# A change to a kernel

A Trainium2 kernel in raw Bass. Each change is traced through the code before it is run; then its result is given, and at the end why.

## The inputs

From the reference program:

~~~python
D_MODEL = 1024
BATCH = 1
SEQ = 256
DEPTH = 2
N_BRANCH = 4
MIX_W = 256
SGU_GROUPS = 4
SGU_CHUNK = 128
N_Q_HEADS = 4
N_KV_HEADS = 2
HEAD_DIM = 64
WINDOW = 128
ROT_DIM = HEAD_DIM // 4
ROPE_THETA = 500000.0
SHORT_CONV = 3
CONFORMER_CONV = 31
N_GROUPS = 4
EXPERTS_PER_GROUP = 4
N_EXPERTS = N_GROUPS * EXPERTS_PER_GROUP
TOP_K = 2
D_EXPERT = 256
EPS = 1e-6
IN_WIDTHS = (MIX_W, MIX_W,
             N_Q_HEADS * HEAD_DIM, N_KV_HEADS * HEAD_DIM, N_KV_HEADS * HEAD_DIM,
             MIX_W, MIX_W, MIX_W,
             MIX_W, MIX_W)
D_IN = sum(IN_WIDTHS)
kernel_name = 'hybrid_gated_branches_hier_moe'
_drawn_inputs = setup_inputs
def setup_inputs(seed: int = 0) -> dict:
    key = jax.random.key(seed)
    ks = jax.random.split(key, 32)
    L = DEPTH
    f32 = jnp.float32
    def nrm(k, shape, scale):
        return jax.random.normal(k, shape, dtype=f32) * scale
    def gain(k, shape):
        return 1.0 + nrm(k, shape, 0.02)
    return {
        'x': nrm(ks[0], (BATCH, SEQ, D_MODEL), 1.0),
        'positions': jnp.broadcast_to(jnp.arange(SEQ, dtype=jnp.int32)[None], (BATCH, SEQ)),
        'norm1_g': gain(ks[1], (L, D_MODEL)),
        'w_in': nrm(ks[2], (L, D_MODEL, D_IN), D_MODEL ** -0.5),
        'sgu_ln_g': gain(ks[3], (L, MIX_W)),
        'sgu_ln_b': nrm(ks[4], (L, MIX_W), 0.02),
        'sgu_w': nrm(ks[5], (L, SGU_GROUPS, SGU_CHUNK, SGU_CHUNK), SGU_CHUNK ** -0.5),
        'sgu_b': gain(ks[6], (L, SGU_GROUPS, SGU_CHUNK)),
        'q_norm_g': gain(ks[7], (L, HEAD_DIM)),
        'k_norm_g': gain(ks[8], (L, HEAD_DIM)),
        'sinks': nrm(ks[9], (L, N_Q_HEADS), 0.5),
        'conv3_w': nrm(ks[10], (L, SHORT_CONV, MIX_W), SHORT_CONV ** -0.5),
        'conv31_w': nrm(ks[11], (L, CONFORMER_CONV, MIX_W), CONFORMER_CONV ** -0.5),
        'conv31_b': nrm(ks[12], (L, MIX_W), 0.02),
        'cnorm_g': gain(ks[13], (L, MIX_W)),
        'cnorm_b': nrm(ks[14], (L, MIX_W), 0.02),
        'w_branch': nrm(ks[15], (L, N_BRANCH, MIX_W, D_MODEL), MIX_W ** -0.5),
        'w_gate': nrm(ks[16], (L, D_MODEL, N_BRANCH * D_MODEL), D_MODEL ** -0.5),
        'b_gate': nrm(ks[17], (L, N_BRANCH * D_MODEL), 0.02),
        'w_o': nrm(ks[18], (L, D_MODEL, D_MODEL), D_MODEL ** -0.5),
        'norm2_g': gain(ks[19], (L, D_MODEL)),
        'w_group': nrm(ks[20], (L, D_MODEL, N_GROUPS), D_MODEL ** -0.5),
        'b_group': nrm(ks[21], (L, N_GROUPS), 0.01),
        'w_expert': nrm(ks[22], (L, D_MODEL, N_EXPERTS), D_MODEL ** -0.5),
        'b_expert': nrm(ks[23], (L, N_EXPERTS), 0.01),
        'w_e_gate': nrm(ks[24], (L, N_EXPERTS, D_MODEL, D_EXPERT), D_MODEL ** -0.5),
        'w_e_up': nrm(ks[25], (L, N_EXPERTS, D_MODEL, D_EXPERT), D_MODEL ** -0.5),
        'w_e_down': nrm(ks[26], (L, N_EXPERTS, D_EXPERT, D_MODEL), D_EXPERT ** -0.5),
    }
def setup_inputs(seed=0):
    import zlib
    import numpy as np
    out = dict(_drawn_inputs(seed))
    spreads = {}
    factors = {'sgu_ln_g': 20.708,
     'sgu_ln_b': 13.836,
     'q_norm_g': 4.017,
     'k_norm_g': 6.623,
     'sinks': 69.518,
     'cnorm_g': 12.097,
     'cnorm_b': 12.986,
     'b_gate': 3.25,
     'b_group': 90.123,
     'b_expert': 20.924,
     'sgu_b': 5.951,
     'norm2_g': 3.518}
    for name, (base, spread) in spreads.items():
        noise = np.random.default_rng([zlib.crc32(name.encode()), seed]).standard_normal(out[name].shape)
        drawn = base * np.exp(spread * noise) if base else spread * noise
        out[name] = __import__('jax').numpy.asarray(drawn.astype(out[name].dtype))
    for name, factor in factors.items():
        out[name] = (out[name] * factor).astype(out[name].dtype)
    return out
~~~

## The kernel

This version passes the check below. Parts that the changes do not touch are left out, as marked.

~~~python
from contextlib import ExitStack
import numpy as np
import concourse.bass as bass
from concourse import mybir
F32 = mybir.dt.float32
F32R = mybir.dt.float32r
I32 = mybir.dt.int32
ALU = mybir.AluOpType
ACT = mybir.ActivationFunctionType
AX = mybir.AxisListType.X
P = 128
EPS = 1e-6
ROPE_THETA = 500000.0
NEG = -1.0e30
RAW = 4
PART = 4
UNIT = 2048
DMAS = 2
def trunk(nc, x_in, positions, norm1_g, w_in, sgu_ln_g, sgu_ln_b, sgu_w, sgu_b, q_norm_g, k_norm_g, sinks,
          conv3_w, conv31_w, conv31_b, cnorm_g, cnorm_b, w_branch, w_gate, b_gate, w_o,
          norm2_g, w_group, b_group, w_expert, b_expert, w_e_gate, w_e_up, w_e_down, out):
    DEPTH, D, D_IN = w_in.shape
    SEQ = x_in.shape[1]
    T = SEQ // P
    KT = D // P
    NBR, MIX = w_branch.shape[1], w_branch.shape[2]
    CT = MIX // P
    GS = sgu_w.shape[1]
    HD = q_norm_g.shape[1]
    NQ = sinks.shape[1]
    NKV = (D_IN - 7 * MIX - NQ * HD) // (2 * HD)
    NH = NQ + NKV
    ROT = HD // 4
    HALF = ROT // 2
    K3, K31 = conv3_w.shape[1], conv31_w.shape[1]
    NG = w_group.shape[2]
    NE = w_expert.shape[2]
    EPG = NE // NG
    F = w_e_gate.shape[3]
    FT = F // P
    NR = NG + NE
# ... lines 42 to 48 left out
    NA, NM = len(units_a), len(units_m)
    assert all(n % r == 0 for n in (NA, NM) for r in (RAW, PART))
    G0, Y0, O0 = 10, 26, 30
    GA = 6
    AHEAD = PART - 1
    def width(n, moe):
        kind, _, h = ("gu", 0, 0) if moe else units_a[n]
        return UNIT // 2 if kind == "in_last" or (kind == "out" and h == 1) else UNIT
    class At:
        def __init__(self, l, passes, moe):
            self.l, self.passes, self.moe = l, passes, moe
        def unit(self, n):
            return (self.l + 1) * NA + self.passes * NM + n if self.moe else self.l * NA + self.passes * NM + n
        def ring(self, n):
            return self.unit(n) + 1
        def slot(self, n, ring):
            return n % ring
        def landed(self, n):
            layers = self.l + 1 if self.moe else self.l
            return 16 * DMAS * (layers * (NA // RAW) + self.passes * (NM // RAW) + n // RAW + 1)
    with ExitStack() as ctx:
        def sb(name, shape, dt=F32):
            return ctx.enter_context(nc.sbuf_tensor(name, shape, dt))
        def sem(name):
            return ctx.enter_context(nc.semaphore(name))
# ... lines 74 to 79 left out
        xn = sb("xn", [P, T, KT, P])
# ... lines 81 to 88 left out
        bx = sb("bx", [P, CT, K3 - 1 + SEQ])
# ... lines 90 to 94 left out
        g2 = sb("g2", [P, KT])
# ... lines 96 to 102 left out
        NROW = K31 + 3 + K3
# ... lines 104 to 125 left out
        ssq = sb("ssq", [P, T])
        rstd = sb("rstd", [P, T])
        v_mu = sb("v_mu", [P, T])
# ... lines 129 to 135 left out
        def take(n):
            at_small[0] += n
            return small[:, at_small[0] - n:at_small[0]]
# ... lines 139 to 142 left out
        cwf = take(NG * 16).rearrange("p (g m) -> p g m", g=NG)
        cwt = take(2 * NG * EPG).rearrange("p (q e) -> p q e", e=EPG)
# ... lines 145 to 148 left out
        tab = sb("tab", [P, 3, 8], I32)
# ... lines 150 to 158 left out
        xg = flat_g[:, 0:4096].rearrange("p (k s) -> p k s", k=KT)
# ... lines 160 to 182 left out
        bank = [ctx.enter_context(nc.psum_tensor(f"bank{i}", [P, 512], F32)) for i in range(8)]
# ... lines 184 to 187 left out
        x_loaded, pos_loaded = sem("x_loaded"), sem("pos_loaded")
# ... lines 189 to 195 left out
        def S(name):
            if name not in names:
                names[name] = sem(name)
            return names[name]
        DVE_STEPS = 159
        class Steps:
            def __init__(self, eng, s):
                self.eng, self.s, self.n = eng, s, 0
                self.base = 0
            def at(self, base):
                self.base, self.n = base, 0
            def do(self, ins):
                ins.then_inc(self.s, 1)
                self.n += 1
                self.eng.wait_ge(self.s, self.base + self.n)
            def mark(self, ins):
                ins.then_inc(self.s, 1)
                self.n += 1
                return self.n
            def upto(self, n):
                self.eng.wait_ge(self.s, self.base + n)
        block = ctx.enter_context(nc.Block())
        @block.sync
        def _(sp):
            sp.dma_start(posi[:, :], positions[0].rearrange("(t p) -> p t", p=P),
                         allow_slow_non_contiguous=True).then_inc(pos_loaded, 16)
            for t in range(T):
                sp.dma_start(x[:, t, :], x_in[0, P * t:P * t + P, :]).then_inc(x_loaded, 16)
            def norm_gains(l):
                sp.dma_start(g1[:, :], norm1_g[l].rearrange("(p c) -> p c", c=KT)).then_inc(par_g, 16)
# ... lines 226 to 241 left out
            def row(w, l):
                return w[l].unsqueeze(0).to_broadcast([P, w.shape[1]])
            def router_parameters(l):
                sp.dma_start(wr[:, :, 0:NG], w_group[l].rearrange("(p c) e -> p c e", c=KT)).then_inc(par_r, 16)
                sp.dma_start(wr[:, :, NG:NR], w_expert[l].rearrange("(p c) e -> p c e", c=KT)).then_inc(par_r, 16)
                sp.dma_start(rb[0:NG, :], b_group[l].unsqueeze(1)).then_inc(par_r, 16)
                sp.dma_start(rb[NG:NR, :], b_expert[l].unsqueeze(1)).then_inc(par_r, 16)
                sp.dma_start(g2[:, :], norm2_g[l].rearrange("(p c) -> p c", c=KT)).then_inc(par_r, 16)
            def load(at, n, kind, i, h, l, e=None, table=False):
                slot = at.slot(n, RAW)
                sp.wait_ge(split_done, at.ring(n))
                if table:
                    sp.wait_ge(S("tab_ready"), l + 1)
                dst = raw[:, slot, :]
                for j in range(DMAS):
# ... lines 257 to 286 left out
            def first_units(at, l):
                for n in range(AHEAD):
                    load(at, n, *units_a[n], l)
# ... lines 290 to 294 left out
            with sp.Fori(0, DEPTH) as l:
# ... lines 296 to 304 left out
                with sp.Fori(NG - 1, npass) as p:
                    g = sp.value_load(tab[0:1, 0, bass.ds(p, 1)], min_val=0, max_val=NG - 1)
                    at = At(l, before + p, True)
                    for n, (kind, i, h) in enumerate(units_m):
                        load(at, n, kind, i, h, l, g * EPG + i)
                nxt = (l + 1) % DEPTH
                first_units(At(l + 1, before + npass, False), nxt)
                sp.wait_ge(S("x_mid"), 4 * (l + 1))
                norm_gains(nxt)
                mixer_parameters(nxt)
                sp.wait_ge(S("gp_hi"), before + l + 1)
                router_parameters(nxt)
            for t in range(T):
                sp.wait_ge(S("x_out"), 2 * T * DEPTH + 2 * t + 2)
                sp.dma_start(out[0, P * t:P * t + P, :], x[:, t, :]).then_inc(stored, 16)
            sp.wait_ge(par_a, 16 * 14 * (DEPTH + 1))
            sp.wait_ge(par_g, 16 * (DEPTH + 1))
            sp.wait_ge(par_r, 16 * 5 * (DEPTH + 1))
            sp.wait_ge(stored, 16 * T)
        @block.gpsimd
        def _(pool):
            k = [0]
            def step(ins):
                ins.then_inc(pool_consts, 1)
                k[0] += 1
                pool.wait_ge(pool_consts, k[0])
# ... lines 331 to 367 left out
            for half in range(2):
# ... lines 369 to 375 left out
                g.memset(mhalf[:, :], -0.5).then_inc(consts, 1)
            def power(ready, n, dst, src, width, done, l):
                pool.wait_ge(S(ready), l + 1)
                g.tensor_tensor(dst, src, mhalf[:, 0:width], ALU.pow).then_inc(S(done), 1)
            pool.wait_ge(consts, 2)
            with pool.Fori(0, DEPTH) as l:
                power("n1_ms", 0, rstd[:, :], ssq[:, :], T, "n1_rs", l)
                power("v_ms", 0, v_rs[:, :], v_ss[:, :], T, "v_rs_done", l)
                power("qk_ms", 0, qkrs[:, :], qkss[:, :], T * NH, "qk_rs", l)
                power("n2_ms", 0, rstd[:, :], ssq[:, :], T, "n2_rs", l)
            pool.drain()
        @block.scalar
        def _(act):
            a = nc.scalar
            def hi(at, n):
                slot = at.slot(n, RAW)
                act.wait_ge(landed[slot], at.landed(n))
                act.wait_ge(unit_used, at.ring(n))
                w = width(n, at.moe)
                a.activation(w_hi[:, at.slot(n, PART), 0:w], raw[:, slot, 0:w], ACT.Copy).then_inc(hi_done, 1)
            def used(at, n):
                act.wait_ge(unit_used, at.unit(n) + PART + 1)
            def scale_rows(l, n, t):
                act.wait_ge(S(n + "_rs"), l + 1)
                a.activation(xn[:, t, :, :], x[:, t, :].rearrange("q (p c) -> q c p", c=KT), ACT.Identity,
                             scale=rstd[:, t:t + 1]).then_inc(S(n + "_xa"), 1)
            act.wait_ge(S("angles"), 1)
            a.activation(cos_sin[:, :, :, :], rope[:, 0, 0:2, 0:2, :], ACT.Sin).then_inc(S("rope_ready"), 1)
            act.wait_ge(x_loaded, 16 * T)
            for n in range(AHEAD):
                hi(At(0, 0, False), n)
            act.wait_ge(S("tab_zero"), 1)
            with act.Fori(0, DEPTH) as l:
                before = act.value_load(tab[0:1, 0, 7:8], min_val=0, max_val=DEPTH * (NG + 1))
                at = At(l, before, False)
                for t in range(T):
                    act.wait_ge(S("x_out"), 2 * T * l + 2 * t + 2)
                    a.activation(xn[:, t, :, :].rearrange("p k s -> p (k s)"), x[:, t, :], ACT.Square,
                                 accum_out=ssq[:, t:t + 1]).then_inc(S("n1_ssq"), 1)
                scale_rows(l, "n1", 0)
                act.wait_ge(par_g, 16 * (l + 1))
                for k in range(KT):
# ... lines 418 to 448 left out
                def gate(b):
                    used(at, G0 + 2 * b + 1)
                    for t in range(T):
                        if b == 6 and t == 0:
                            act.wait_ge(S("o_done"), l + 1)
                        a.activation(gates[:, b, t, :], bank[(2 * b + t + 1) % 4][:, :],
                                     ACT.Sigmoid).then_inc(S("gates_done"), 1)
# ... lines 456 to 465 left out
                for t in range(T):
                    for h in range(NQ):
                        a.activation(sc[t][:, h, :], sc[t][:, h, :], ACT.Exp, bias=st[:, 1, t, h:h + 1],
                                     accum_out=st[:, 2, t, h:h + 1]).then_inc(S("exp_done"), 1)
                a.activation(st[:, 4, :, :].rearrange("p t h -> p (t h)"), st[:, 3, :, :].rearrange("p t h -> p (t h)"),
                             ACT.Exp).then_inc(S("exp_done"), 1)
# ... lines 472 to 495 left out
                a.activation(d_sig[:, :, :].rearrange("p c s -> p (c s)"), d_acc[:, :, :].rearrange("p c s -> p (c s)"),
                             ACT.Square).then_inc(S("dsq_done"), 1)
                hi(at, 27)
                gate(6)
# ... lines 500 to 523 left out
                for t in range(T):
                    act.wait_ge(S("x_mid"), 4 * l + 2 * t + 2)
                    a.activation(xn[:, t, :, :].rearrange("p k s -> p (k s)"), x[:, t, :], ACT.Square,
                                 accum_out=ssq[:, t:t + 1]).then_inc(S("n2_ssq"), 1)
                scale_rows(l, "n2", 0)
                act.wait_ge(par_r, 16 * 5 * (l + 1))
                for k in (0, 1, 4, 5):
                    act.wait_ge(S("n2_t"), 4 * l + k // 2 + 1)
                    a.activation(h32[:, k, :], bank[4 + k // 2][:, 256 * (k % 2):256 * (k % 2) + 256], ACT.Identity,
                                 scale=g2[:, k:k + 1]).then_inc(S("h32_act"), 1)
                for t in range(T):
                    if t == 0:
                        act.wait_ge(S("n2_xa"), l + 1)
                    else:
                        act.wait_ge(S("n2_xd"), l + 1)
                    a.activation(xt_hi[:, t, :, :], xn[:, t, :, :], ACT.Copy).then_inc(S("xt_hi_done"), 1)
                hi(at, 2)
                act.wait_ge(S("gd_done"), l + 1)
                a.activation(r4[:, 2, :, :].rearrange("p t g -> p (t g)"), r4[:, 1, :, :].rearrange("p t g -> p (t g)"),
                             ACT.Exp).then_inc(S("ge_done"), 1)
                for k in range(GA):
                    act.wait_ge(S("g_tp"), KT * l + k + 1)
                    a.activation(xg[:, k, :], bank[4 + k % 4][:, :], ACT.Identity,
                                 scale=g2[:, k:k + 1]).then_inc(S("g_act"), 1)
                    if k == 3:
                        act.wait_ge(S("dm_done"), l + 1)
                        a.activation(r1[:, 8, :], r1[:, 7, :], ACT.Exp).then_inc(S("x2_done"), 1)
                act.wait_ge(S("cmf_done"), l + 1)
                a.activation(cmr[:, :, 0:8], cmf[:, :, :], ACT.Copy).then_inc(S("cm_hi_done"), 1)
                act.wait_ge(S("tab_ready"), l + 1)
                act.wait_ge(S("g_dve"), (KT - GA) * (l + 1))
                act.wait_ge(S("g_act"), GA * (l + 1))
                a.activation(g_hi[:, :, :], xg[:, :, 0:P], ACT.Copy).then_inc(S("gp_hi"), 1)
                npass = act.value_load(tab[0:1, 0, 6:7], min_val=NG, max_val=NG + 1)
                with act.Fori(0, npass) as p:
                    tile = act.value_load(tab[0:1, 1, bass.ds(p + 1, 1)], min_val=0, max_val=NG - 1)
                    PP = before + p
                    at = At(l, PP, True)
                    def silu(e):
                        act.wait_ge(unit_used, at.unit((1, 3, 6, 9)[e]) + PART + 1)
                        a.activation(sil[:, e % 2, :], bank[6 + e % 2][:, 0:F], ACT.Silu).then_inc(S("sil_done"), 1)
                    def hidden(e):
                        act.wait_ge(S("hid_tp"), EPG * PP + e + 1)
                        a.activation(hd_hi[:, e % 2, :, :].rearrange("p f s -> p (f s)"), bank[6 + e % 2][:, 0:F],
                                     ACT.Copy).then_inc(S("hd_hi_done"), 1)
# ... lines 569 to 584 left out
                    silu(3)
                    a.activation(g_hi[:, :, :], xg[:, :, bass.ds(tile * P, P)], ACT.Copy).then_inc(S("gp_hi"), 1)
                    ahead = At(l, PP + 1, True)
                    hi(ahead, 0)
                    hidden(3)
                    hi(ahead, 1)
                    for h in range(2):
                        if h == 0:
                            act.wait_ge(S("y_bank"), PP + 1)
                        else:
                            used(at, 11)
                        a.activation(z_hi[:, 512 * h:512 * h + 512], bank[4 + h][:, :], ACT.Copy).then_inc(S("z_hi_done"), 1)
                    hi(ahead, 2)
        @block.vector
        def _(dve):
            v = nc.vector
            step = Steps(dve, dve_step)
            def lo(at, n):
                slot, part = at.slot(n, RAW), at.slot(n, PART)
                dve.wait_ge(hi_done, at.unit(n) + 1)
                w = width(n, at.moe)
                v.tensor_tensor(w_lo[:, part, 0:w], raw[:, slot, 0:w], w_hi[:, part, 0:w].bitcast(F32),
                                ALU.subtract).then_inc(split_done, 1)
            def bc(ap, shape, axis):
                return ap.unsqueeze(axis).to_broadcast(shape)
            v.memset(dpad[:, :, 0:K31 - 1], 0.0).then_inc(split_done, RAW)
            v.memset(bx[:, 0, 0:K3 - 1], 0.0).then_inc(unit_used, PART)
            v.memset(bx[:, 1, 0:K3 - 1], 0.0).then_inc(S("x_out"), 2 * T)
            step.do(v.memset(tab_f[:, :, :], 0.0))
            v.tensor_copy(tab[:, :, :], tab_f[:, :, :]).then_inc(S("tab_zero"), 1)
            dve.wait_ge(pos_loaded, 16)
            ang = rope[:, 0, 0:2, 0:2, :]
            cyc = rope[:, 1, 0:2, 0:2, :]
            posf = ssq
            step.do(v.tensor_copy(posf[:, :], posi[:, :]))
            inv = [float(np.float32(ROPE_THETA ** (-2.0 * j / ROT))) for j in range(HALF)]
            for j in range(HALF):
                step.do(v.tensor_scalar(ang[:, 1, :, j], posf[:, :], inv[j], None, ALU.mult))
            step.do(v.tensor_scalar(cyc[:, 1], ang[:, 1], float(np.float32(1 / (2 * np.pi))), None, ALU.mult))
            step.do(v.tensor_scalar(cyc[:, 0], cyc[:, 1], 0.25, None, ALU.add))
            big = float(1.5 * 2 ** 23)
            step.do(v.tensor_scalar(cyc, cyc, big, None, ALU.add))
            step.do(v.tensor_scalar(cyc, cyc, big, None, ALU.subtract))
            step.do(v.tensor_copy(ang[:, 0], ang[:, 1]))
# ... lines 629 to 639 left out
            n_first = step.n
            def rstd_input(l, n):
                dve.wait_ge(S(n + "_ssq"), T * (l + 1))
                v.tensor_scalar(ssq[:, :], ssq[:, :], 1.0 / D, EPS, ALU.mult, ALU.add).then_inc(S(n + "_ms"), 1)
            def scale_rows(l, n, t):
                dve.wait_ge(S(n + "_rs"), l + 1)
                v.tensor_scalar(xn[:, t, :, :], x[:, t, :].rearrange("q (p c) -> q c p", c=KT), rstd[:, t:t + 1], None,
                                ALU.mult).then_inc(S(n + "_xd"), 1)
            for n in range(AHEAD):
                lo(At(0, 0, False), n)
                if n < 2:
                    dve.wait_ge(pool_consts, 24 + 3 * n)
                    v.tensor_copy(bsel[:, 4 * n:4 * n + 4, :].rearrange("p b s -> p (b s)"),
                                  bsel_f[0:16, 0:512]).then_inc(S("bsel_copied"), 1)
            with dve.Fori(0, DEPTH) as l:
                before = dve.value_load(tab[0:1, 0, 7:8], min_val=0, max_val=DEPTH * (NG + 1))
                step.at(n_first + DVE_STEPS * l)
                at = At(l, before, False)
                rstd_input(l, "n1")
                scale_rows(l, "n1", 1)
                for k in range(KT):
                    dve.wait_ge(S("h_hi_done"), KT * l + 2 * (k // 2) + 2)
# ... lines 662 to 682 left out
                step.do(v.tensor_reduce(v_ss[:, :], v_sq, AX, ALU.add))
                v.tensor_scalar(v_ss[:, :], v_ss[:, :], 1.0 / MIX, EPS, ALU.mult, ALU.add).then_inc(S("v_ms"), 1)
                lo(at, 6)
                dve.wait_ge(S("v_rs_done"), l + 1)
# ... lines 687 to 694 left out
                step.do(v.tensor_reduce(qkss[:, :], qk[:, :, :, :].rearrange("p t h d -> p (t h) d"), AX, ALU.add))
                v.tensor_scalar(qkss[:, :], qkss[:, :], 1.0 / HD, EPS, ALU.mult, ALU.add).then_inc(S("qk_ms"), 1)
                lo(at, 8)
                lo(at, 9)
# ... lines 699 to 719 left out
                lo(at, 11)
                used = lambda n: dve.wait_ge(unit_used, at.unit(n) + PART + 1)
                used(7)
                dve.wait_ge(S("win_act"), 7 * l + 6)
# ... lines 724 to 776 left out
                step.do(v.tensor_tensor(st[:, 3, :, :], bc(snk[:, :], [P, T, NQ], 1), st[:, 0, :, :], ALU.subtract))
                v.tensor_scalar(st[:, 1, :, :], st[:, 0, :, :], -1.0, None, ALU.mult).then_inc(S("mx_done"), 1)
                lo(at, 16)
                lo(at, 17)
# ... lines 781 to 815 left out
                dve.wait_ge(S("dvar_done"), l + 1)
                v.tensor_scalar(dn[0], bank[5][:, 0:SEQ], 1.0 / MIX, EPS, ALU.mult, ALU.add).then_inc(S("dv_done"), 1)
                lo(at, 29)
                dve.wait_ge(S("dr0_done"), l + 1)
# ... lines 820 to 824 left out
                def conformer_low():
                    dve.wait_ge(S("y_hi_done"), 4 * (l + 1))
                    v.tensor_tensor(y_lo[:, 3, :], d_sig[:, :, :].rearrange("p c s -> p (c s)"),
                                    y_hi[:, 3, :].bitcast(F32), ALU.subtract).then_inc(S("y_lo_done"), 1)
                def merge(n):
                    dve.wait_ge(S("gates_done"), 16 * l + 4 * n + 4)
                    def add(i):
                        t, h = i // 2, i % 2
                        dst = merged[:, t, 512 * h:512 * h + 512]
                        dve.wait_ge(S("y_evac"), 16 * l + 4 * n + i + 1)
                        if n > 1:
                            dve.wait_ge(S("m_add"), 12 * l + 4 * (n - 2) + i + 1)
                        v.tensor_tensor(dst, dst, gates[:, 2 * n + h, t, :], ALU.add).then_inc(S("m_add"), 1)
# ... lines 838 to 857 left out
                for q in range(4):
                    dve.wait_ge(S("m_hi_done"), 4 * l + q + 1)
                    v.tensor_tensor(h_lo[:, 2 * q:2 * q + 2, :].rearrange("p k s -> p (k s)"), bank[q][:, :],
                                    h_hi[:, 2 * q:2 * q + 2, :].rearrange("p k s -> p (k s)").bitcast(F32),
                                    ALU.subtract).then_inc(S("m_lo_done"), 1)
                for n in range(31, NA):
                    lo(at, n)
                at_m = At(l, before, True)
                lo(at_m, 0)
                lo(at_m, 1)
                used(NA - 1)
                for i in range(4):
                    xs = x[:, i // 2, 512 * (i % 2):512 * (i % 2) + 512]
                    v.tensor_tensor(xs, bank[4 + i][:, :], xs, ALU.add).then_inc(S("x_mid"), 1)
                at = at_m
                rstd_input(l, "n2")
                scale_rows(l, "n2", 1)
                dve.wait_ge(par_r, 16 * 5 * (l + 1))
                for k in (2, 3, 6, 7):
# ... lines 877 to 884 left out
                dve.wait_ge(S("lt_done"), l + 1)
                v.tensor_scalar(lt[:, :], bank[0][0:NR, 0:SEQ], rb[:, 0:1], None, ALU.add).then_inc(S("lt_sb"), 1)
                dve.wait_ge(S("lg_tp"), l + 1)
                step.do(v.tensor_copy(lg[:, :, :], bank[1][:, 0:T * NR].rearrange("p (t r) -> p t r", t=T)))
# ... lines 889 to 892 left out
                def first_max(dst, val, m, i):
                    step.do(v.tensor_reduce(m, val, AX, ALU.max))
                    step.do(v.tensor_tensor(dst, val, b4(m), ALU.is_equal))
                    step.do(v.tensor_tensor(dst, dst, wi(0), ALU.mult))
                    step.do(v.tensor_reduce(r1[:, i, :], dst, AX, ALU.max))
                    step.do(v.tensor_tensor(dst, dst, b4(r1[:, i, :]), ALU.is_equal))
# ... lines 899 to 920 left out
                for t in range(T):
                    v.tensor_scalar(sel[:, t, :], iota[:, :], r1[:, 17, t:t + 1], None, ALU.is_equal).then_inc(S("sel_done"), 1)
                for t in range(T):
                    v.tensor_scalar(diag[:, t, :], ident[:, :], r1[:, 17, t:t + 1], None, ALU.mult).then_inc(S("diag_done"), 1)
                step.do(v.tensor_tensor(pr, el, bc(goh, [P, T, NG, EPG], 3), ALU.mult))
                ein, oh1, e2, oh2 = r4[:, 4], r4[:, 5], r4[:, 6], r4[:, 7]
# ... lines 927 to 953 left out
                step.do(v.tensor_reduce(tab_f[:, 0, 6:7], cnt[:, 1, :], AX, ALU.add))
                step.do(v.tensor_scalar(tab_f[:, 0, 6:7], tab_f[:, 0, 6:7], float(NG), None, ALU.add))
                step.do(v.tensor_tensor(tab_f[:, 0, 7:8], tab_f[:, 0, 7:8], tab_f[:, 0, 6:7], ALU.add))
                v.tensor_copy(tab[:, :, :], tab_f[:, :, :]).then_inc(S("tab_ready"), 1)
                dve.wait_ge(S("posb_done"), l + 1)
                step.do(v.tensor_copy(posb[:, :], bank[3][:, 0:SEQ]))
                dve.wait_ge(S("cw_done"), l + 1)
                step.do(v.tensor_copy(cwf[:, :, :], bank[0][:, 0:NG * 16].rearrange("p (g n) -> p g n", g=NG)))
                step.do(v.tensor_tensor(cwt[:, :, :].rearrange("p (m g) e -> p g m e", m=2),
                                        cwf[:, :, 0:8].rearrange("p g (m e) -> p g m e", m=2),
                                        cwf[:, :, 8:16].rearrange("p g (m e) -> p g m e", m=2), ALU.add))
                for k in range(GA, KT):
                    if k == KT - 1:
                        dve.wait_ge(S("tab_ready"), l + 1)
                    dve.wait_ge(S("g_tp"), KT * l + k + 1)
                    v.tensor_scalar(xg[:, k, :], bank[4 + k % 4][:, :], g2[:, k:k + 1], None, ALU.mult).then_inc(S("g_dve"), 1)
                assert step.n == DVE_STEPS, ("dve steps of a layer", step.n)
                npass = dve.value_load(tab[0:1, 0, 6:7], min_val=NG, max_val=NG + 1)
                dve.wait_ge(S("gp_hi"), before + l + 1)
                v.tensor_tensor(g_lo[:, :, :], xg[:, :, 0:P], g_hi[:, :, :].bitcast(F32), ALU.subtract).then_inc(S("gp_lo"), 1)
                v.memset(sel_t.bitcast(F32), 0.0).then_inc(S("selt_done"), 1)
                with dve.Fori(0, npass) as p:
                    tile = dve.value_load(tab[0:1, 1, bass.ds(p, 1)], min_val=0, max_val=NG - 1)
                    tile_next = dve.value_load(tab[0:1, 1, bass.ds(p + 1, 1)], min_val=0, max_val=NG - 1)
                    cw = dve.value_load(tab[0:1, 2, bass.ds(p, 1)], min_val=0, max_val=2 * NG - 1)
                    PP = before + p
                    at = At(l, PP, True)
                    cwf2 = cwt.rearrange("p q e -> p (q e)")
                    def hidden(e):
                        dve.wait_ge(S("sil_done"), EPG * PP + e + 1)
                        v.scalar_tensor_tensor(out=hid[:, e % 2, :], in0=sil[:, e % 2, :],
                                               scalar=cwf2[:, bass.ds(cw * EPG + e, 1)], in1=bank[6 + e % 2][:, F:2 * F],
                                               op0=ALU.mult, op1=ALU.mult).then_inc(S("hid_done"), 1)
                    def hidden_lo(e):
                        dve.wait_ge(S("hd_hi_done"), EPG * PP + e + 1)
                        v.tensor_tensor(hd_lo[:, e % 2, :, :].rearrange("p f s -> p (f s)"), bank[6 + e % 2][:, 0:F],
                                        hd_hi[:, e % 2, :, :].rearrange("p f s -> p (f s)").bitcast(F32),
                                        ALU.subtract).then_inc(S("hd_lo_done"), 1)
# ... lines 992 to 1021 left out
                    lo(ahead, 2)
                dve.wait_ge(S("scattered"), before + npass + l + 1)
                for i in range(4):
                    xs = x[:, i // 2, 512 * (i % 2):512 * (i % 2) + 512]
                    v.tensor_tensor(xs, bank[i][:, :], xs, ALU.add).then_inc(S("x_out"), 1)
                dve.wait_ge(S("x_out"), 2 * T * (l + 2))
        @block.tensor
        def _(pe):
            mm = nc.tensor.matmul
            tp = nc.tensor.transpose
            def ready(at, n):
                pe.wait_ge(split_done, at.unit(n) + RAW + 1)
            def three(ps, a2, b2, first, last, shared=False):
                mm(ps, a2[0], b2[0], start=first, stop=False, skip_group_check=shared)
                mm(ps, a2[1], b2[0], start=False, stop=False, skip_group_check=shared)
                return mm(ps, a2[0], b2[1], start=False, stop=last, skip_group_check=shared)
            def parts(at, n, shape, **kw):
                s = at.slot(n, PART)
                return [w[:, s, :].rearrange(shape, **kw) for w in (w_hi, w_lo)]
            def both(pair, *ix):
                return [w[(slice(None),) + ix] for w in pair]
            H = [h_hi, h_lo]
            pe.wait_ge(consts, 2)
            pe.wait_ge(S("tab_zero"), 1)
            with pe.Fori(0, DEPTH) as l:
# ... lines 1047 to 1064 left out
                def tokens(job, b2, k, t, first, last, col=0, n=512, shared=False):
                    return three(bank[job][:, col:col + n], both(H, k, slice(P * t, P * t + P)), b2, first, last, shared)
                def channels(job, wp, k, kk, f, first, last):
                    fb = f % 2
                    return three(bank[job][:, 256 * fb:256 * fb + 256], both(wp, kk, slice(P * f, P * f + P)),
                                 both(H, k), first and fb == 0, last, True)
# ... lines 1071 to 1135 left out
                def score(ps, h, tq, tk):
                    r = slice(HD * (h // 2), HD * (h // 2) + HD)
                    return mm(ps, qk_t[r, tq, P * (h % 2):P * (h % 2) + P], qk_t[r, tk, 2 * P:3 * P], start=True, stop=True)
# ... lines 1139 to 1196 left out
                Y = [y_hi, y_lo]
# ... lines 1198 to 1225 left out
                for j, (_, k0, tiles) in enumerate(units_a[O0:]):
# ... lines 1227 to 1232 left out
                            t, h = i // 2, i % 2
                            last = three(bank[4 + i][:, :], both(H, k, slice(P * t, P * t + P)),
                                         both(wp, c, slice(512 * h, 512 * h + 512)), k == 0, k == KT - 1)
                    last.then_inc(unit_used, 1)
                pe.wait_ge(S("n2_xa"), l + 1)
                pe.wait_ge(S("n2_xd"), l + 1)
                for k in range(KT):
                    for t in range(T):
                        c = 256 * (k % 2) + P * t
                        last = tp(bank[4 + k // 2][:, c:c + P], xn[:, t, k, :], ident[:, :])
                    if k % 2:
                        last.then_inc(S("n2_t"), 1)
# ... lines 1245 to 1261 left out
                pe.wait_ge(S("xt_lo_done"), T * (l + 1))
                for k in range(KT):
                    if k >= 4:
                        pe.wait_ge(S("g_act"), GA * l + k - 4 + 1)
                    for i in range(2 * T):
                        last = mm(bank[4 + k % 4][:, :], (xt_hi, xt_lo)[i % 2][:, i // 2, k, :], sel[:, i // 2, :],
                                  start=i == 0, stop=i == 2 * T - 1)
                    last.then_inc(S("g_tp"), 1)
                    if k == 3:
                        pe.wait_ge(S("diag_done"), T * (l + 1))
# ... lines 1272 to 1276 left out
                        last = mm(bank[0][:, 16 * g:16 * g + 16], sel[:, t, P * g:P * g + P], cmr[:, t, :],
                                  start=t == 0, stop=t == T - 1)
                last.then_inc(S("cw_done"), 1)
                pe.wait_ge(S("g_act"), GA * (l + 1))
                pe.wait_ge(S("g_dve"), (KT - GA) * (l + 1))
                pe.wait_ge(S("tab_ready"), l + 1)
                for i in range(4):
                    mm(bank[i][:, :], bsel[0:4, 4, :], bsel[0:4, 0:4, :].rearrange("p b s -> p (b s)"), start=True, stop=False,
                       skip_group_check=True)
                def scatter():
                    for i in range(4):
                        t, h = i // 2, i % 2
                        for zz in (z_hi, z_lo):
                            last = mm(bank[i][:, :], sel_t[:, P * t:P * t + P], zz[:, 512 * h:512 * h + 512],
                                      start=False, stop=zz is z_lo, skip_group_check=True)
                    last.then_inc(S("scattered"), 1)
                npass = pe.value_load(tab[0:1, 0, 6:7], min_val=NG, max_val=NG + 1)
                with pe.Fori(0, npass) as p:
                    PP = before + p
                    at = At(l, PP, True)
                    pe.wait_ge(S("gp_lo"), PP + l + 1)
                    G = [g_hi, g_lo]
                    HD_ = [hd_hi, hd_lo]
                    def gate_up(e, h, n):
                        ready(at, n)
                        wp = parts(at, n, "p (w c f) -> p w c f", w=2, c=4)
                        for c in range(4):
                            k = 4 * h + c
                            last = three(bank[6 + e % 2][:, :].rearrange("p (w f) -> p w f", w=2), both(G, k),
                                         [w[:, :, c, :] for w in wp], k == 0, k == KT - 1)
                        last.then_inc(unit_used, 1)
                    def hidden_tp(e):
                        pe.wait_ge(S("hid_done"), EPG * PP + e + 1)
                        for f in range(FT):
                            last = tp(bank[6 + e % 2][:, P * f:P * f + P], hid[:, e % 2, P * f:P * f + P], ident[:, :])
                        last.then_inc(S("hid_tp"), 1)
                    def down(e, n):
                        ready(at, n)
                        pe.wait_ge(S("hd_lo_done"), EPG * PP + e + 1)
                        wp = parts(at, n, "p (c m) -> p c m", c=FT)
                        for h in range(2):
                            if e == EPG - 1 and h == 1:
                                last.then_inc(S("y_bank"), 1)
                            for f in range(FT):
                                last = three(bank[4 + h][:, :], both(HD_, e % 2, f), both(wp, f, slice(512 * h, 512 * h + 512)),
                                             e == 0 and f == 0, e == EPG - 1 and f == FT - 1)
                        last.then_inc(unit_used, 1)
# ... lines 1324 to 1340 left out
                    down(3, 11)
                pe.wait_ge(S("selt_done"), before + npass + l + 1)
                scatter()
_INS = ['x', 'positions', 'norm1_g', 'w_in', 'sgu_ln_g', 'sgu_ln_b', 'sgu_w', 'sgu_b', 'q_norm_g', 'k_norm_g', 'sinks',
        'conv3_w', 'conv31_w', 'conv31_b', 'cnorm_g', 'cnorm_b', 'w_branch', 'w_gate', 'b_gate', 'w_o',
        'norm2_g', 'w_group', 'b_group', 'w_expert', 'b_expert', 'w_e_gate', 'w_e_up', 'w_e_down']
def kernel(**inputs):
# ... lines 1348 to 1351 left out
    for name in _INS:
        a = np.ascontiguousarray(inputs[name])
        arrays[f"in_{name}"] = a
        args.append(nc.dram_tensor(f"in_{name}", a.shape, mybir.dt.from_np(a.dtype), kind="ExternalInput").ap())
    args.append(nc.dram_tensor("out_x", inputs["x"].shape, F32, kind="ExternalOutput").ap())
# ... lines 1357 to 1360 left out
~~~

## The check

Each version is built for the chip and then run in the instruction-level simulator with its race detector on. The run must end, and the outputs must be finite and agree with the reference within bounds. A version can fail by a data race, a semaphore race, a deadlock, NaN or inf, wrong values, a read of memory that it has not written, or a refusal by the build. The simulator fills memory that was never written with NaN and refuses most reads of bytes that still belong to an earlier tile. The race detector takes semaphore waits and drains, with what follows from them, as order. Queue order serves between TensorE's matmuls and transposes, except in the row-tile case below; on another engine it does not order a compute instruction's write after an earlier compute instruction's read, whatever the distance. It also counts as data races, when nothing orders them, two engines on one PSUM bank and 32-partition quadrant, reads included; two matmuls from different row tiles of one tiling mode into one bank and quadrant; and two Pool instructions in which different Q7 cores both read or both write the same 16 partitions, the cores being counted from each operand's start partition. A wait on an engine's compute instruction covers its earlier compute instructions. Most reads of SBUF or PSUM bytes last written under another tensor's name are refused, padding included.

## Change 1, to the kernel above

~~~diff
--- before.py
+++ after.py
@@ -49,7 +49,6 @@
     NA, NM = len(units_a), len(units_m)
     assert all(n % r == 0 for n in (NA, NM) for r in (RAW, PART))
     G0, Y0, O0 = 10, 26, 30
-    GA = 6
     AHEAD = PART - 1
     def width(n, moe):
         kind, _, h = ("gu", 0, 0) if moe else units_a[n]
@@ -197,7 +196,7 @@
             if name not in names:
                 names[name] = sem(name)
             return names[name]
-        DVE_STEPS = 159
+        DVE_STEPS = 158
         class Steps:
             def __init__(self, eng, s):
                 self.eng, self.s, self.n = eng, s, 0
@@ -315,7 +314,7 @@
                 sp.wait_ge(S("gp_hi"), before + l + 1)
                 router_parameters(nxt)
             for t in range(T):
-                sp.wait_ge(S("x_out"), 2 * T * DEPTH + 2 * t + 2)
+                sp.wait_ge(S("x_out"), 2 * T * (DEPTH - 1) + 2 * t + 2)
                 sp.dma_start(out[0, P * t:P * t + P, :], x[:, t, :]).then_inc(stored, 16)
             sp.wait_ge(par_a, 16 * 14 * (DEPTH + 1))
             sp.wait_ge(par_g, 16 * (DEPTH + 1))
@@ -378,11 +377,12 @@
                 pool.wait_ge(S(ready), l + 1)
                 g.tensor_tensor(dst, src, mhalf[:, 0:width], ALU.pow).then_inc(S(done), 1)
             pool.wait_ge(consts, 2)
+            power("n1_ms", 0, rstd[:, :], ssq[:, :], T, "n1_rs", 0)
             with pool.Fori(0, DEPTH) as l:
-                power("n1_ms", 0, rstd[:, :], ssq[:, :], T, "n1_rs", l)
                 power("v_ms", 0, v_rs[:, :], v_ss[:, :], T, "v_rs_done", l)
                 power("qk_ms", 0, qkrs[:, :], qkss[:, :], T * NH, "qk_rs", l)
                 power("n2_ms", 0, rstd[:, :], ssq[:, :], T, "n2_rs", l)
+                power("n1_ms", 0, rstd[:, :], ssq[:, :], T, "n1_rs", l + 1)
             pool.drain()
         @block.scalar
         def _(act):
@@ -401,17 +401,18 @@
                              scale=rstd[:, t:t + 1]).then_inc(S(n + "_xa"), 1)
             act.wait_ge(S("angles"), 1)
             a.activation(cos_sin[:, :, :, :], rope[:, 0, 0:2, 0:2, :], ACT.Sin).then_inc(S("rope_ready"), 1)
+            def square(t):
+                a.activation(xn[:, t, :, :].rearrange("p k s -> p (k s)"), x[:, t, :], ACT.Square,
+                             accum_out=ssq[:, t:t + 1]).then_inc(S("n1_ssq"), 1)
             act.wait_ge(x_loaded, 16 * T)
+            for t in range(T):
+                square(t)
             for n in range(AHEAD):
                 hi(At(0, 0, False), n)
             act.wait_ge(S("tab_zero"), 1)
             with act.Fori(0, DEPTH) as l:
                 before = act.value_load(tab[0:1, 0, 7:8], min_val=0, max_val=DEPTH * (NG + 1))
                 at = At(l, before, False)
-                for t in range(T):
-                    act.wait_ge(S("x_out"), 2 * T * l + 2 * t + 2)
-                    a.activation(xn[:, t, :, :].rearrange("p k s -> p (k s)"), x[:, t, :], ACT.Square,
-                                 accum_out=ssq[:, t:t + 1]).then_inc(S("n1_ssq"), 1)
                 scale_rows(l, "n1", 0)
                 act.wait_ge(par_g, 16 * (l + 1))
                 for k in range(KT):
@@ -541,7 +542,7 @@
                 act.wait_ge(S("gd_done"), l + 1)
                 a.activation(r4[:, 2, :, :].rearrange("p t g -> p (t g)"), r4[:, 1, :, :].rearrange("p t g -> p (t g)"),
                              ACT.Exp).then_inc(S("ge_done"), 1)
-                for k in range(GA):
+                for k in range(KT):
                     act.wait_ge(S("g_tp"), KT * l + k + 1)
                     a.activation(xg[:, k, :], bank[4 + k % 4][:, :], ACT.Identity,
                                  scale=g2[:, k:k + 1]).then_inc(S("g_act"), 1)
@@ -551,8 +552,7 @@
                 act.wait_ge(S("cmf_done"), l + 1)
                 a.activation(cmr[:, :, 0:8], cmf[:, :, :], ACT.Copy).then_inc(S("cm_hi_done"), 1)
                 act.wait_ge(S("tab_ready"), l + 1)
-                act.wait_ge(S("g_dve"), (KT - GA) * (l + 1))
-                act.wait_ge(S("g_act"), GA * (l + 1))
+                act.wait_ge(S("g_act"), KT * (l + 1))
                 a.activation(g_hi[:, :, :], xg[:, :, 0:P], ACT.Copy).then_inc(S("gp_hi"), 1)
                 npass = act.value_load(tab[0:1, 0, 6:7], min_val=NG, max_val=NG + 1)
                 with act.Fori(0, npass) as p:
@@ -595,6 +595,9 @@
                             used(at, 11)
                         a.activation(z_hi[:, 512 * h:512 * h + 512], bank[4 + h][:, :], ACT.Copy).then_inc(S("z_hi_done"), 1)
                     hi(ahead, 2)
+                for t in range(T):
+                    act.wait_ge(S("x_out"), 2 * T * l + 2 * t + 2)
+                    square(t)
         @block.vector
         def _(dve):
             v = nc.vector
@@ -609,13 +612,13 @@
                 return ap.unsqueeze(axis).to_broadcast(shape)
             v.memset(dpad[:, :, 0:K31 - 1], 0.0).then_inc(split_done, RAW)
             v.memset(bx[:, 0, 0:K3 - 1], 0.0).then_inc(unit_used, PART)
-            v.memset(bx[:, 1, 0:K3 - 1], 0.0).then_inc(S("x_out"), 2 * T)
+            v.memset(bx[:, 1, 0:K3 - 1], 0.0)
             step.do(v.memset(tab_f[:, :, :], 0.0))
             v.tensor_copy(tab[:, :, :], tab_f[:, :, :]).then_inc(S("tab_zero"), 1)
             dve.wait_ge(pos_loaded, 16)
             ang = rope[:, 0, 0:2, 0:2, :]
             cyc = rope[:, 1, 0:2, 0:2, :]
-            posf = ssq
+            posf = v_mu
             step.do(v.tensor_copy(posf[:, :], posi[:, :]))
             inv = [float(np.float32(ROPE_THETA ** (-2.0 * j / ROT))) for j in range(HALF)]
             for j in range(HALF):
@@ -645,6 +648,14 @@
                 dve.wait_ge(S(n + "_rs"), l + 1)
                 v.tensor_scalar(xn[:, t, :, :], x[:, t, :].rearrange("q (p c) -> q c p", c=KT), rstd[:, t:t + 1], None,
                                 ALU.mult).then_inc(S(n + "_xd"), 1)
+            def rstd_input(l, n):
+                dve.wait_ge(S(n + "_ssq"), T * (l + 1))
+                v.tensor_scalar(ssq[:, :], ssq[:, :], 1.0 / D, EPS, ALU.mult, ALU.add).then_inc(S(n + "_ms"), 1)
+            rstd_input(0, "n1")
+            def scale_rows(l, n, t):
+                dve.wait_ge(S(n + "_rs"), l + 1)
+                v.tensor_scalar(xn[:, t, :, :], x[:, t, :].rearrange("q (p c) -> q c p", c=KT), rstd[:, t:t + 1], None,
+                                ALU.mult).then_inc(S(n + "_xd"), 1)
             for n in range(AHEAD):
                 lo(At(0, 0, False), n)
                 if n < 2:
@@ -655,7 +666,6 @@
                 before = dve.value_load(tab[0:1, 0, 7:8], min_val=0, max_val=DEPTH * (NG + 1))
                 step.at(n_first + DVE_STEPS * l)
                 at = At(l, before, False)
-                rstd_input(l, "n1")
                 scale_rows(l, "n1", 1)
                 for k in range(KT):
                     dve.wait_ge(S("h_hi_done"), KT * l + 2 * (k // 2) + 2)
@@ -865,8 +875,11 @@
                 at_m = At(l, before, True)
                 lo(at_m, 0)
                 lo(at_m, 1)
-                used(NA - 1)
                 for i in range(4):
+                    if i == 0:
+                        dve.wait_ge(S("o_half"), l + 1)
+                    elif i == 2:
+                        used(NA - 1)
                     xs = x[:, i // 2, 512 * (i % 2):512 * (i % 2) + 512]
                     v.tensor_tensor(xs, bank[4 + i][:, :], xs, ALU.add).then_inc(S("x_mid"), 1)
                 at = at_m
@@ -959,19 +972,16 @@
                 step.do(v.tensor_copy(posb[:, :], bank[3][:, 0:SEQ]))
                 dve.wait_ge(S("cw_done"), l + 1)
                 step.do(v.tensor_copy(cwf[:, :, :], bank[0][:, 0:NG * 16].rearrange("p (g n) -> p g n", g=NG)))
-                step.do(v.tensor_tensor(cwt[:, :, :].rearrange("p (m g) e -> p g m e", m=2),
-                                        cwf[:, :, 0:8].rearrange("p g (m e) -> p g m e", m=2),
-                                        cwf[:, :, 8:16].rearrange("p g (m e) -> p g m e", m=2), ALU.add))
-                for k in range(GA, KT):
-                    if k == KT - 1:
-                        dve.wait_ge(S("tab_ready"), l + 1)
-                    dve.wait_ge(S("g_tp"), KT * l + k + 1)
-                    v.tensor_scalar(xg[:, k, :], bank[4 + k % 4][:, :], g2[:, k:k + 1], None, ALU.mult).then_inc(S("g_dve"), 1)
+                v.tensor_tensor(cwt[:, :, :].rearrange("p (m g) e -> p g m e", m=2),
+                                cwf[:, :, 0:8].rearrange("p g (m e) -> p g m e", m=2),
+                                cwf[:, :, 8:16].rearrange("p g (m e) -> p g m e", m=2), ALU.add).then_inc(S("cw_read"), 1)
                 assert step.n == DVE_STEPS, ("dve steps of a layer", step.n)
-                npass = dve.value_load(tab[0:1, 0, 6:7], min_val=NG, max_val=NG + 1)
+                dve.wait_ge(S("cw_read"), l + 1)
+                dve.wait_ge(S("tab_ready"), l + 1)
                 dve.wait_ge(S("gp_hi"), before + l + 1)
                 v.tensor_tensor(g_lo[:, :, :], xg[:, :, 0:P], g_hi[:, :, :].bitcast(F32), ALU.subtract).then_inc(S("gp_lo"), 1)
                 v.memset(sel_t.bitcast(F32), 0.0).then_inc(S("selt_done"), 1)
+                npass = dve.value_load(tab[0:1, 0, 6:7], min_val=NG, max_val=NG + 1)
                 with dve.Fori(0, npass) as p:
                     tile = dve.value_load(tab[0:1, 1, bass.ds(p, 1)], min_val=0, max_val=NG - 1)
                     tile_next = dve.value_load(tab[0:1, 1, bass.ds(p + 1, 1)], min_val=0, max_val=NG - 1)
@@ -1024,7 +1034,7 @@
                 for i in range(4):
                     xs = x[:, i // 2, 512 * (i % 2):512 * (i % 2) + 512]
                     v.tensor_tensor(xs, bank[i][:, :], xs, ALU.add).then_inc(S("x_out"), 1)
-                dve.wait_ge(S("x_out"), 2 * T * (l + 2))
+                rstd_input(l + 1, "n1")
         @block.tensor
         def _(pe):
             mm = nc.tensor.matmul
@@ -1233,6 +1243,8 @@
                             t, h = i // 2, i % 2
                             last = three(bank[4 + i][:, :], both(H, k, slice(P * t, P * t + P)),
                                          both(wp, c, slice(512 * h, 512 * h + 512)), k == 0, k == KT - 1)
+                            if k == KT - 1 and i == 1:
+                                last.then_inc(S("o_half"), 1)
                     last.then_inc(unit_used, 1)
                 pe.wait_ge(S("n2_xa"), l + 1)
                 pe.wait_ge(S("n2_xd"), l + 1)
@@ -1262,7 +1274,7 @@
                 pe.wait_ge(S("xt_lo_done"), T * (l + 1))
                 for k in range(KT):
                     if k >= 4:
-                        pe.wait_ge(S("g_act"), GA * l + k - 4 + 1)
+                        pe.wait_ge(S("g_act"), KT * l + k - 4 + 1)
                     for i in range(2 * T):
                         last = mm(bank[4 + k % 4][:, :], (xt_hi, xt_lo)[i % 2][:, i // 2, k, :], sel[:, i // 2, :],
                                   start=i == 0, stop=i == 2 * T - 1)
@@ -1277,8 +1289,7 @@
                         last = mm(bank[0][:, 16 * g:16 * g + 16], sel[:, t, P * g:P * g + P], cmr[:, t, :],
                                   start=t == 0, stop=t == T - 1)
                 last.then_inc(S("cw_done"), 1)
-                pe.wait_ge(S("g_act"), GA * (l + 1))
-                pe.wait_ge(S("g_dve"), (KT - GA) * (l + 1))
+                pe.wait_ge(S("cw_read"), l + 1)
                 pe.wait_ge(S("tab_ready"), l + 1)
                 for i in range(4):
                     mm(bank[i][:, :], bsel[0:4, 4, :], bsel[0:4, 0:4, :].rearrange("p b s -> p (b s)"), start=True, stop=False,
~~~

### Trace

1. The hunks in order.
- `GA` is removed and `DVE_STEPS` goes from 159 to 158.
- SP's output wait on `x_out` drops by 2T.
- Pool's n1 `power` goes before the loop and to the loop's end with `l + 1`.
- ACT's n1 `square` goes before the loop and to the layer's end; it touches `x`, `xn`, `ssq`, `n1_ssq`.
- ACT evacuates all KT tiles into `xg` from banks 4-7. Waits use `g_act` with KT, and `g_dve` goes.
- The `x_out` pre-increment goes and `posf` becomes `v_mu`.
- `rstd_input(0, "n1")` precedes the DVE loop, and `rstd_input(l + 1, "n1")` ends each layer in place of the `x_out` self-wait.
- DVE's first two `x_mid` adds wait on the new `o_half`; `used(NA - 1)` moves to i = 2.
- The `cwt` add increments `cw_read` instead of being a step. DVE's k = 6, 7 scaling goes and `value_load(npass)` moves.
- PE adds `o_half`, changes its `g_act` counts, and waits `cw_read` before the `bank[0..3]` base matmuls.

2. `x_out` counts, with T = 2 and DEPTH = 2. Its increments are now only the four adds per layer: 4 after l = 0, 8 after l = 1. ACT waits `2 * T * l + 2 * t + 2`: 2, 4, then 6, 8. SP waits 6 for t = 0 and 8 for t = 1. Adds i = 0, 1 write x tile 0 and i = 2, 3 write tile 1, so each value matches its tile.

3. `bx[:, 1]`'s memset lost its increment. Is it then unordered with later users of bx? The next instruction is `step.do(v.memset(tab_f...))`, and DVE waits for it. A wait on a compute instruction covers the engine's earlier compute ones.

4. n1 counts. `n1_ssq` gets 2 before the loop, then 4 and 6. `rstd_input(0)` waits 2; `rstd_input(l + 1)` waits `T * (l + 2)`, which is 4 then 6. `n1_ms` reaches 1, 2, 3. Pool waits 1, then `l + 1 + 1` = 2, 3. `n1_rs` reaches 1 before layer 0, and both `scale_rows` wait `l + 1`: 1, 2. The third result goes unread, and nothing waits for a fourth.

5. Startup deadlock? ACT's squares follow `wait_ge(S("angles"), 1)` and `x_loaded` 32, and angles come from DVE before `rstd_input(0)`. DVE then waits for ACT's squares. Pool reaches its first power after its constants, which may need `bsel_copied` from DVE. DVE issues those copies in the AHEAD loop after `rstd_input(0)`, which needs nothing from Pool, so no cycle forms. `mhalf` is covered by `pool.wait_ge(consts, 2)`, which stands before the moved power.

6. `posf = v_mu`: a [P, T] F32 tensor. It is written under its own name by `step.do(v.tensor_copy(posf...))`, then read by stepped multiplies, each waited for. Any v_mu write inside the loop is later. `ssq` is thereby free for ACT's early squares; with the old alias those would have collided. ACT writes both ssq columns before DVE reads them, so no NaN enters.

7. Layer-end square against older accesses. It writes `xn` and `ssq`. The xn readers of n2 are PE transposes, ACT's `xt_hi` copies and DVE work behind `xt_lo_done`. `x_out` comes from DVE after `scattered`, hence after PE, which had waited `xt_lo_done`. For ACT's own earlier reads, PE's gather through `g_tp` consumes xt_hi before that. The ssq reader was Pool's n2 power, and ACT waited `n2_rs` before scaling. `rstd` is rewritten by Pool after `n1_ms`, which follows ACT's squares and therefore both n2 scalings: ACT's by its position before a waited increment, DVE's by position. All are ordered.

8. The removed DVE wait `x_out >= 2T(l+2)`. DVE reads x in the next layer's `scale_rows(l, "n1", 1)`. Path: adds → `x_out` 4l+4 → ACT square → `n1_ssq` → DVE `rstd_input`. The replacement wait therefore covers all four adds. Banks 0-3 also have their evacuation ordered before `n1_xa` and `n1_xd`. PE's waits at the head of its layer are in left-out lines, not changed by the diff.

9. `o_half`. PE marks `k == KT - 1 and i == 1` once per layer. The mark is on bank 5's last `three`; bank 4's last came earlier for i = 0 at the same k. The loop headers are left out, but i within c, or c within i, both give this order. The Trainium skill's TensorE page states that matmuls complete in program order. DVE then reads banks 4 and 5 while PE writes 6 and 7: different banks, no collision. For i = 2, 3 `used(NA - 1)` covers banks 6 and 7. The count is 1 per layer against `l + 1`.

10. x rewritten earlier: are DVE's own n1 reads of x ordered? PE's o units follow the whole mixer, which consumes xn from both scalings, so `o_half` implies them. ACT's n2 square of tile 0 may now start at `x_mid` 4l+2, while PE finishes banks 6, 7. It writes xn[:, 0] and ssq[:, 0], whose n1 users are done by then, and PE is reading h parts and weights. SP's g1 reload waits `x_mid` 4(l+1), still after `used(NA - 1)`.

11. The gather. PE k = 4..7 waits `g_act` 8l+1 .. 8l+4, exactly the evacuation of k - 4 from the same bank. For l = 1: 9..12, where layer 0 left 8. ACT waits `g_tp` 8l+k+1, from 1 to 8. At k = 3 ACT stops for `dm_done`, but it has already issued four `g_act` increments, so PE can finish k = 7 without it. PE's `diag_done` needs DVE only, and DVE no longer waits on `g_tp`. No cycle.

12. `xg` columns for k = 6, 7 are now written by ACT, `flat_g[:, 3072:4096]`. If DVE router scratch shared those columns, this would race. The view definitions in lines 160-182 are left out. What is printed is that gates use flat storage earlier, and their DVE reads precede `x_mid`, which ACT waited for. Operands are legal: PSUM in, SBUF F32 out, `g2` scale ready through `par_r`. ACT then waits `g_act` 8(l+1) before the `g_hi` copy reads xg; DVE's `g_lo` waits `gp_hi` and inherits this.

13. `cw_read`. The chain is `cwf` copy out of bank 0 as a step, then `cwt` add with `cw_read`. PE waits `l + 1` before `start=True` into bank 0. `posb`'s read of bank 3 is an earlier step. Is PE missing the removed g_act/g_dve waits? Between there and the pass only banks 0-3 are written. Banks 4-7 wait for `gp_lo`, which follows `gp_hi` and so all eight evacuations. DVE's own use of `cwt` in `hidden` follows `dve.wait_ge(S("cw_read"), l + 1)`.

14. Steps: one `step.do` was removed per layer, 159 - 1 = 158. The xg multiplies were not steps, and `rstd_input` is not one, so `n_first` is sound too. `tab_ready` is waited before the moved `value_load`. SP's g2 reload waits `gp_hi` at before + l + 1, after every g2 read by ACT and, through `tab_ready`, DVE.

15. Duplicate definitions of `rstd_input` and `scale_rows` are identical. The last layer's extra squares only read x while SP reads it too. Pool's last power is drained.

16. Forecast: every count and order traced closes. The riskiest new access is DVE reading banks 4, 5 and writing x at `o_half`, closed by `if k == KT - 1 and i == 1` together with in-order matmul completion. The residue is unseen aliasing of xg's last columns and unseen uses of the removed names. The version is expected to pass.

Verdict before the run: it passes the check (chance of passing: 88 in 100).

### Result

The version passed the check.

## Why change 1 passed

A near version failed with a semaphore race:

~~~text
SemaphoreRace: Activation (I-1047) waits for semaphore $107 x_loaded >= 16, which can be met by SP (I-53) (incremented it to 16) and also by SP (I-54) (incremented it to 32): on hardware the wait may pass after either.
~~~

From that version to this one:

~~~diff
--- before.py
+++ after.py
@@ -405,6 +405,6 @@
                 a.activation(xn[:, t, :, :].rearrange("p k s -> p (k s)"), x[:, t, :], ACT.Square,
                              accum_out=ssq[:, t:t + 1]).then_inc(S("n1_ssq"), 1)
+            act.wait_ge(x_loaded, 16 * T)
             for t in range(T):
-                act.wait_ge(x_loaded, 16 * (t + 1))
                 square(t)
             for n in range(AHEAD):
~~~

The change adds `square(t)` before ACT's layer loop, so `x` is first read there right after SP's loads. Both loads increment one semaphore: `sp.dma_start(x[:, t, :], ...).then_inc(x_loaded, 16)`, for t = 0 and 1 (T = 256 / 128 = 2). What keeps the read right is `act.wait_ge(x_loaded, 16 * T)` before the loop. It asks for 32, a value that is reached only when both loads are complete.

The near version waited inside the loop with `act.wait_ge(x_loaded, 16 * (t + 1))`. Its first wait asked for 16. The message says that SP (I-53) can meet it (incrementing to 16), and also SP (I-54) (to 32). The wait therefore does not name tile 0's load. The rule that decides the case: where two loads in flight share a semaphore, the increment that a wait does not count must be ordered after the wait or after the increment that it counts, and the second load's increment is ordered after neither. The Trainium skill's DMA page gives the chip side: a transfer's engines finish independently, so with two transfers in flight on one semaphore, 16 can be made up from parts of both, before tile 0 has fully landed. No chip run is shown.

The layer-end squares do not use `x_loaded`. They wait on `x_out` values made by DVE's ordered adds.

The trace in hindsight. The forecast was right, but no step tested the wait that the near version broke. Step 5 only mentions `x_loaded` 32 while looking for a deadlock; it does not ask whether two DMAs share the semaphore.

False step: 12, "What is printed is that gates use flat storage earlier". The printed lines give only `xg = flat_g[:, 0:4096]`; the definition of `gates` is left out.

False step: 6, "with the old alias those would have collided". ACT's early squares stand after `act.wait_ge(S("angles"), 1)`. The angles are computed from `posf` by stepped multiplies that DVE waits for, so the printed reads of `posf` are over before ACT writes `ssq`. Those lines show no collision under the old alias.

Step 5 guessed about Pool's constants and `bsel_copied`, step 6 about later `v_mu` writes, step 8 left PE's waits at the layer head open, step 9 the loop headers, and step 12 the aliasing of `xg`'s last columns. The pass settles these for the simulator's check only.

To carry over. When a first read of DMA-loaded tiles is moved or split per tile, check whether the loads share one semaphore: with both in flight, of the waits on that semaphore only one for the full total shows that either tile has landed.
